# A change to a kernel

A Trainium2 kernel in raw Bass. Each change is traced through the code before it is run; then its result is given, and at the end why.

## The inputs

From the reference program:

~~~python
D_MODEL = 1024
BATCH = 1
SEQ = 512
DEPTH = 2
DEC_BATCH = 8
DEC_SEQ = 16
PAST_LEN = 512
CHUNK = 64
MIX_WIDTH = D_MODEL
RET_HEADS = 4
RET_HEAD_DIM = 64
RET_WIDTH = RET_HEADS * RET_HEAD_DIM
FOX_HEADS = 8
FOX_HEAD_DIM = 64
FOX_WIDTH = FOX_HEADS * FOX_HEAD_DIM
CONV_DIM = MIX_WIDTH - RET_WIDTH - FOX_WIDTH
CONV_W = 3
FFN_CONV_W = 3
D_FF = 256 * ((8 * D_MODEL // 3 + 255) // 256)
FOX_QBLOCK = 128
ROPE_BASE = 10000.0
NORM_EPS = 1e-6
PROJ_SIZES = (RET_WIDTH,) * 4 + (FOX_WIDTH,) * 3 + (FOX_HEADS,) + (CONV_DIM,) * 3
PROJ_DIM = sum(PROJ_SIZES)
kernel_name = "hybrid_streaming_retention_fox_conv"
_drawn_inputs = setup_inputs
def setup_inputs(seed: int = 0) -> dict:
    key = jax.random.key(seed)
    ks = jax.random.split(key, 24)
    f32 = jnp.float32
    nrm = lambda k, shape, sc: jax.random.normal(k, shape, f32) * sc
    return {
        "x_prompt": nrm(ks[0], (BATCH, SEQ, D_MODEL), 1.0),
        "x_sample": nrm(ks[1], (DEC_BATCH, DEC_SEQ, D_MODEL), 1.0),
        "cache_fox_k": nrm(ks[2], (DEPTH, DEC_BATCH, PAST_LEN, FOX_HEADS, FOX_HEAD_DIM), 1.0),
        "cache_fox_v": nrm(ks[3], (DEPTH, DEC_BATCH, PAST_LEN, FOX_HEADS, FOX_HEAD_DIM), 1.0),
        "cache_fox_logf": jax.nn.log_sigmoid(jax.random.uniform(ks[4], (DEPTH, DEC_BATCH, PAST_LEN, FOX_HEADS), f32, 1.0, 6.0)),
        "state_ret": nrm(ks[5], (DEPTH, DEC_BATCH, RET_HEADS, RET_HEAD_DIM, RET_HEAD_DIM), 0.3),
        "state_conv": nrm(ks[6], (DEPTH, DEC_BATCH, CONV_W - 1, CONV_DIM), 1.0),
        "state_ffn_conv": nrm(ks[7], (DEPTH, DEC_BATCH, FFN_CONV_W - 1, D_FF), 1.0),
        "norm_mix": 1.0 + nrm(ks[8], (DEPTH, D_MODEL), 0.02),
        "w_in": nrm(ks[9], (DEPTH, D_MODEL, PROJ_DIM), D_MODEL ** -0.5),
        "ret_gn_gain": 1.0 + nrm(ks[10], (DEPTH, RET_WIDTH), 0.02),
        "fox_q_gain": 1.0 + nrm(ks[11], (DEPTH, FOX_HEADS, FOX_HEAD_DIM), 0.02),
        "fox_k_gain": 1.0 + nrm(ks[12], (DEPTH, FOX_HEADS, FOX_HEAD_DIM), 0.02),
        "fox_f_bias": jax.random.uniform(ks[13], (DEPTH, FOX_HEADS), f32, 1.0, 6.0),
        "conv_w": nrm(ks[14], (DEPTH, CONV_W, CONV_DIM), CONV_W ** -0.5),
        "w_out": nrm(ks[15], (DEPTH, MIX_WIDTH, D_MODEL), MIX_WIDTH ** -0.5),
        "norm_ffn": 1.0 + nrm(ks[16], (DEPTH, D_MODEL), 0.02),
        "w_gate": nrm(ks[17], (DEPTH, D_MODEL, D_FF), D_MODEL ** -0.5),
        "w_up": nrm(ks[18], (DEPTH, D_MODEL, D_FF), D_MODEL ** -0.5),
        "ffn_conv_w": nrm(ks[19], (DEPTH, FFN_CONV_W, D_FF), FFN_CONV_W ** -0.5),
        "w_down": nrm(ks[20], (DEPTH, D_FF, D_MODEL), D_FF ** -0.5),
    }
def setup_inputs(seed=0):
    import zlib
    import numpy as np
    out = dict(_drawn_inputs(seed))
    spreads = {}
    factors = {'ret_gn_gain': 6.532, 'fox_q_gain': 8.0, 'fox_k_gain': 2.873}
    for name, (base, spread) in spreads.items():
        noise = np.random.default_rng([zlib.crc32(name.encode()), seed]).standard_normal(out[name].shape)
        drawn = base * np.exp(spread * noise) if base else spread * noise
        out[name] = __import__('jax').numpy.asarray(drawn.astype(out[name].dtype))
    for name, factor in factors.items():
        out[name] = (out[name] * factor).astype(out[name].dtype)
    return out
~~~

## The kernel

This version passes the check below. Parts that the changes do not touch are left out, as marked.

~~~python
from contextlib import ExitStack
import numpy as np
import concourse.bass as bass
from concourse import mybir
F32 = mybir.dt.float32
F32R = mybir.dt.float32r
BF16 = mybir.dt.bfloat16
ACT = mybir.ActivationFunctionType
ALU = mybir.AluOpType
X = mybir.AxisListType.X
P = 128
D = 1024
KT = D // P
SEQ, NB, NS, PAST = 512, 8, 16, 512
NTOK = SEQ + NB * NS
TT = NTOK // P
# ... lines 17 to 21 left out
DFF = 2816
PAIRS = DFF // 256
# ... lines 24 to 27 left out
HALF = NTOK // 2
# ... lines 29 to 31 left out
NLAST = 2 + NB * 2
NCT = 2 + DFF // P
NEG = -1e30
SLOTS = 3
FL, CC, CH, CB, WO, G0 = 4, 22, 24, 26, 28, 36
C0 = 2
SLABS = G0 + 4 + 6 * (PAIRS - 1) + 2
LOOP0 = G0 + 4
DLAST = SLABS - 2
EV = 16
EV_LAST = LOOP0 + EV * (PAIRS - 1)
# ... lines 43 to 89 left out
class Banks:
# ... lines 91 to 101 left out
        for _, bank in jobs:
            per[bank] += 1
        self.per = per
        for key, bank in jobs:
# ... lines 106 to 110 left out
        bank, before, per = self.jobs[key]
        v = l * self.n[bank] + (before + 1)
        return v if per is None else v + it * per[bank]
    def bank(self, key):
        return self.jobs[key][0]
    def wait_room(self, eng, key, l, it=None):
        eng.wait_ge(self.free[self.bank(key)], self.count(key, l, it))
    def wait_full_before(self, eng, key, l, it=None):
        eng.wait_ge(self.full[self.bank(key)], self.count(key, l, it) - 1)
    def wait_full(self, eng, key, l, it=None):
        eng.wait_ge(self.full[self.bank(key)], self.count(key, l, it))
    def wait_taken(self, eng, key, l, it=None):
        eng.wait_ge(self.free[self.bank(key)], self.count(key, l, it) + 1)
    def wait_all_taken(self, eng, keys, l):
        last = {self.bank(key): key for key in sorted(keys, key=lambda key: self.jobs[key][1])}
        for key in last.values():
# ... lines 127 to 141 left out
    o = 0
    for qb in qbs:
        yield qb, o, P * (qb + 1)
        o += P * (qb + 1)
def fox_stat(n, i, par):
    hp, j = divmod(n, 3)
# ... lines 148 to 153 stand in the diff
        ("c2", "S4", "B22"), ("a4", "A22", "T4"))
WINO_BANKS = {"g": {"a": 0, "b": 1, "c": 2}, "u": {"a": 3, "b": 2, "c": 1}}
WINO_OUT = {"a1": (0, 0), "b1": (0, 0), "c1": (1, 1), "a3": (1, 1), "a2": (0, 1), "c2": (0, 1), "a4": (1, 0)}
WINO_SUMS = (("S1", 1), ("S2", 2), ("S3", 4), ("S4", 5))
RING = (2, 3, 4, 5, 6, 7, 8, 0, 1)
def wino_event(kind, i):
# ... lines 160 to 171 left out
    if 1 <= n <= NB:
        jobs += [(("pt", n - 1), 6), (("so", n - 1), 5)]
    if n >= 1:
        jobs.append((("po", n), 7))
    return jobs
# ... lines 177 to 183 stand in the diff
        for g in range(2):
            j(("hT", 0, t, g), (2 * t + g) % 3)
    cb = chunk_banks()
    def chunk(c):
        for t in range(TT):
# ... lines 189 to 199 left out
    for n, (hp, jb) in enumerate(ret_units()):
# ... lines 201 to 224 left out
    for n, (hp, qbs) in enumerate(fox_units()):
# ... lines 226 to 229 left out
    for n, (hp, qbs) in enumerate(fox_units()):
# ... lines 231 to 239 left out
    for t in range(TT):
        for g in range(2):
            j(("hT", 1, t, g), 4 + (2 * t + g) % 4)
    for i in range(4):
        j(("g", "pro", i // 2, i % 2), i)
    for i in range(4):
# ... lines 246 to 252 stand in the diff
    return [(0, HALF, 0)] if half == 0 else [(0, SEQ - HALF, HALF), (SEQ - HALF, HALF, None)]
def build(nc, a):
    with ExitStack() as ctx:
        sems = {}
        def sem(name):
            sems[name] = ctx.enter_context(nc.semaphore(name))
            return sems[name]
        bank = [ctx.enter_context(nc.psum_tensor(f"bank{i}", [P, 512], F32)) for i in range(8)]
        B = Banks([sem(f"full{i}") for i in range(8)], [sem(f"free{i}") for i in range(8)])
# ... lines 262 to 292 left out
        hhi = own("hhi", [P, KT, NTOK], F32R)
        hlo = own("hlo", [P, KT, NTOK], F32R)
        taps = own("taps", [P, NCT, NTAP])
        last = own("last", [P, NCT, NLAST])
# ... lines 297 to 309 left out
        (fqg, fkg, gng, t2f, qbd) = region(
            [("fqg", [P, FW], F32), ("fkg", [P, FW], F32), ("gng", [P, RW], F32)],
            [("t2f", [P, 4, HALF], F32)],
# ... lines 313 to 317 left out
        (fqT, fkT, fv, h11, h12, guhi, gulo, gact, t2h, t2l, s1, s2) = region(
            [("fqT", [P, 4, NTOK], F32), ("fkT", [P, 4, NTOK], F32), ("fv", [P, TT, FW], F32)],
            [("h11", [P, 4, HALF], F32), ("h12", [P, 4, HALF], F32)],
            [("guhi", [P, 2, NTOK], F32R), ("gulo", [P, 2, NTOK], F32R), ("gact", [P, 2, NY], F32),
             ("t2h", [P, 4, HALF], F32R), ("t2l", [P, 4, HALF], F32R), ("s1", [P, 512], F32), ("s2", [P, 512], F32)])
        (gs, t4h) = region([("gs", [P, TT, RW], F32)], [("t4h", [P, 4, HALF], F32R)])
        (rT, kw, rv, decp, decs, s0, kb, kT, vb, _, pTf, _, ycv, rows, gpad, gu, _, lrows, t4l, s3, s4, _, _, _, h21, h22,
         _, _, _, xhi, xlo) = region(
# ... lines 326 to 331 left out
            [("gpad", [P, 2, PADDED], F32), ("gu", [P, 2, NTOK], F32), ("gap", [P, 512], F32),
             ("lrows", [NLAST, CW + DFF], F32), ("t4l", [P, 4, HALF], F32R), ("s3", [P, 512], F32), ("s4", [P, 512], F32)],
            [("by_gpad", [P, 2, PADDED], F32), ("by_gu", [P, 2, NTOK], F32), ("by_gap", [P, 512], F32),
             ("h21", [P, 4, HALF], F32), ("h22", [P, 4, HALF], F32)],
            [("by_gpad2", [P, 2, PADDED], F32), ("by_gu2", [P, 2, NTOK], F32), ("by_gap2", [P, 512], F32),
             ("xhi", [P, 3, 512], F32R), ("xlo", [P, 3, 512], F32R)])
        (upad, ccs, t3h, t3l, kbo, flr, vm, gnd, gnsq, _, roT, lc, lcd, lexp, nct) = region(
            [("upad", [P, 2, PADDED], F32), ("ccs", [P, 2, NTOK], F32)],
            [("t3h", [P, 4, HALF], F32R), ("t3l", [P, 4, HALF], F32R)],
# ... lines 341 to 347 left out
        (xn, t1h, t1l, tA, n2, n1, ptr, rso, qw, pf, ps, pTs, ob) = region(
            [("xn", [P, 2, D], F32)],
            [("t1h", [P, 4, HALF], F32R), ("t1l", [P, 4, HALF], F32R)],
# ... lines 351 to 358 left out
        t_full = {"T1": h11, "T2": t2f, "T3": h12, "T4": h21}
        t_hi_lo = {"B11": (hhi[:, 0:4, 0:HALF], hlo[:, 0:4, 0:HALF]), "B21": (hhi[:, 4:8, 0:HALF], hlo[:, 4:8, 0:HALF]),
                   "B22": (hhi[:, 4:8, HALF:], hlo[:, 4:8, HALF:]), "T1": (t1h, t1l), "T2": (t2h, t2l),
                   "T3": (t3h, t3l), "T4": (t4h, t4l)}
        def part(hi, s):
            main, extra = (whi, xhi) if hi else (wlo, xlo)
# ... lines 365 to 403 left out
        h_hi = sem("h_hi")
# ... lines 405 to 426 left out
        fss = sem("fss")
        frs = sem("frs")
        fn_ready = sem("fn_ready")
        k_stored = [sem(f"k_stored{i}") for i in range(2)]
        stores = sem("stores")
# ... lines 432 to 437 stand in the diff
        q_ready = sem("q_ready")
        smax = sem("smax")
        u_last = sem("u_last")
        gpad_hist = sem("gpad_hist")
        gconv = sem("gconv")
        gsilu = sem("gsilu")
        gu_hi = sem("gu_hi")
        gu_ready = sem("gu_ready")
        glast = sem("glast")
        t_sum = sem("t_sum")
        t_hi = sem("t_hi")
# ... lines 449 to 454 stand in the diff
        def mark(first, n, key):
            for s_ in range(first, first + n - 1):
                used_index[s_] = len(used_index)
            final[first + n - 1] = key
        mark(0, 4, ("c", 0, TT - 1))
# ... lines 460 to 466 left out
        mark(G0, 2, ("g", "pro", 1, 1))
        mark(G0 + 2, 2, ("u", "pro", 1, 1))
# ... lines 469 to 485 left out
        LOADS = [UNTIL_LOOP[s] + PER_TURN[s] * (PAIRS - 1) + (s > 0) for s in range(SLOTS)]
# ... lines 487 to 489 left out
        def wait_loaded_loop(eng, j, l, it):
            if j == 5:
                eng.wait_ge(up1_in, it * 16 + 16 * (l * (PAIRS - 1) + 1))
# ... lines 493 to 495 left out
        def nth(n, l, more=1):
            return l * EVENTS + (n if n < DLAST else EV_LAST + n - DLAST) + more
# ... lines 498 to 501 left out
        def nth_sum(kind, i, l, it):
            return it * 8 + (l * 8 * (PAIRS - 1) + (0 if kind == "g" else 4) + i + 1)
# ... lines 504 to 507 left out
        def forget_part(n, lo_):
            k = 4 * (n - FL)
            return wfl[:, k:k + 4, lo_, :]
# ... lines 511 to 520 left out
        def _(sp):
# ... lines 522 to 533 left out
            def slab_src(n, l):
# ... lines 535 to 543 left out
                if n < G0:
                    c, i = divmod(n - WO, 4)
                    return w_tile(a["w_out"], l, 2 * i, 2, 512 * c, 512)
                w, i = (a["w_gate"], n - G0) if n < G0 + 2 else (a["w_up"], n - G0 - 2)
# ... lines 548 to 551 left out
            def down_src(l, it, c):
                v = a["w_down"][bass.ds(l, 1), bass.ds(it * 256, 256) if it is not None else
                                slice((PAIRS - 1) * 256, DFF), :]
# ... lines 555 to 574 left out
            for l in range(DEPTH):
# ... lines 576 to 660 left out
                def ffn_loads(it, further):
                    for j, e in ((3, 4), (4, 6)):
                        load(LOOP0 + j, l, ffn_src(j, it), (e, it))
                    for j, e in ((2, 7), (0, 8), (1, 13)) if further else ():
                        load(LOOP0 + j, l, ffn_src(j, it + 1), (e, it))
                    if further:
# ... lines 667 to 677 left out
                with sp.Fori(0, PAIRS - 2) as it:
                    ffn_loads(it, True)
                ffn_loads(PAIRS - 2, False)
                for c, e in ((0, 8), (1, 13)):
                    load(DLAST + c, l, down_src(l, None, c), (e, PAIRS - 2))
                if l + 1 < DEPTH:
                    B.wait_full(sp, ("g", "loop", "a4"), l, PAIRS - 2)
                    apart(sp)
                    wait_lo(sp, 15, l, PAIRS - 2)
                    apart(sp)
                    first_loads(l + 1, l + 1)
                for g in range(2, 6):
                    B.wait_taken(sp, ("last", g), l)
                    apart(sp)
                sp.wait_ge(gu_ready, l * PAIRS + PAIRS)
                apart(sp)
                for k_, (p_, s_), c0, c1 in ((0, ("p_conv", "s_conv"), 0, CW), (1, ("p_ffn", "s_ffn"), CW, CW + DFF)):
                    sp.dma_start(a[p_][bass.ds(l, 1)].rearrange("o b w c -> (o b w) c"), lrows[0:2, c0:c1]).then_inc(stores, 16)
                    sp.dma_start(a[s_][bass.ds(l, 1)].rearrange("o b w c -> (o b w) c"), lrows[2:18, c0:c1]).then_inc(stores, 16)
# ... lines 697 to 710 left out
        def _(pool):
# ... lines 712 to 724 left out
            def norm(which, l):
                for t in range(TT):
                    pool.wait_ge(sumsq, l * (2 * TT) + which * TT + t + 1)
                    apart(pool)
                    rsqrt(SS + t, VAR + t, RS + t, 1, 1.0 / D, rstd)
            for l in range(DEPTH):
                norm(0, l)
# ... lines 732 to 773 left out
                for ft in range(2):
                    pool.tensor_copy(last[:, ft, 0:2], upad[:, ft, SEQ:SEQ + 2])
                    pool.tensor_copy(last[:, ft, 2:18].rearrange("p (b w) -> p b w", b=NB),
# ... lines 777 to 798 left out
                norm(1, l)
# ... lines 800 to 809 left out
                def ffn_last(c):
                    for f in range(2):
                        lp = last[:, bass.ds(c + f, 1), :] if not isinstance(c, int) else last[:, c + f:c + f + 1, :]
# ... lines 813 to 833 left out
                pool.wait_ge(gconv, l * (2 * PAIRS) + 2)
                apart(pool)
                ffn_last(2)
                def ffn_side(it, further):
                    ffn_pads(it * 2 + 4)
                    weight_sums("u", it, it)
                    pool.wait_ge(gconv, it * 2 + (l * (2 * PAIRS) + 4))
                    apart(pool)
                    ffn_last(it * 2 + 4)
                    if further:
                        weight_sums("g", it + 1, it)
                with pool.Fori(0, PAIRS - 2) as it:
                    ffn_side(it, True)
                ffn_side(PAIRS - 2, False)
        @block.scalar
        def _(act):
            split_to = [0]
            def split(n, l):
                wait_loaded(act, n, l)
                if n in (FL, FL + 1):
                    act.activation(forget_part(n, 0), forget_raw(n), ACT.Copy).then_inc(hi_split, 1)
                    return
                act.activation(whi[:, slot(n), 0:width(n)], raw[:, slot(n), 0:width(n)], ACT.Copy).then_inc(hi_split, 1)
            def upto(n, l):
                while split_to[0] <= n:
                    if split_to[0] >= SLOTS or l == 0:
                        wait_used(act, split_to[0] - SLOTS, l)
                    elif split_to[0] == 0:
                        B.wait_full(act, ("u", "loop", "a4"), l - 1, PAIRS - 2)
                    else:
                        B.wait_full(act, ("d", "end", split_to[0] - 1, TT - 1), l - 1)
                    split(split_to[0], l)
                    split_to[0] += 1
            def part_hi(kind, i, l, it):
# ... lines 868 to 874 left out
                act.activation(by_k(part(True, wino_block(kind, i))), src, ACT.Copy).then_inc(hi_split, 1)
# ... lines 876 to 887 left out
            def down_hi(c, l, it):
                wait_loaded_loop(act, 2 + c, l, it)
                act.activation(whi[:, c, :], raw[:, slot(LOOP0 + 2 + c), :], ACT.Copy).then_inc(hi_split, 1)
            def norm(which, l, splits):
                def rounded(t):
                    for g in range(2):
                        B.wait_full(act, ("hT", which, t, g), l)
# ... lines 895 to 900 stand in the diff
                        upto(1, l)
                    if t < TT:
                        act.wait_ge(x_in[t], 16)
                        act.wait_ge(x_done, l * (2 * TT) + (which * TT + TT + t + 1))
                        if t >= 2:
                            B.wait_full(act, ("hT", which, t - 2, 1), l)
# ... lines 907 to 912 stand in the diff
            act.activation(xn[:, 1, 0:1], mhalf[:, 0:1], ACT.Square)
            for l in range(DEPTH):
                split_to[0] = 0
                def evac(key, out, l, it=None, view=None):
                    B.wait_full(act, key, l, it)
                    src = bank[B.bank(key)][:, :] if view is None else view(bank[B.bank(key)])
                    act.activation(out, src, ACT.Copy).then_inc(B.free[B.bank(key)], 1)
                def quad(b):
                    return b[:, :].rearrange("p (c n) -> p c n", c=4)
                norm(0, l, {0: 0, 1: 2} if l == 0 else {0: 0, 2: 1, 3: 2})
# ... lines 923 to 927 left out
                for half in range(2):
                    evac(("fl", half), flr[:, half * HALF:(half + 1) * HALF], l, view=lambda b: b[0:2 * FH, 0:HALF])
                upto(C0 + 6, l)
                def silu_tile(t):
# ... lines 932 to 934 left out
                    act.activation(rv[:, t, :], bk[:, 0:256], ACT.Copy).then_inc(B.free[B.bank(("c", 1, t))], 1)
                def turned(name, dst, n, l):
                    for t in range(TT):
                        if name == "rt" and t == TT - 1:
                            for t_ in range(2):
                                silu_tile(t_)
# ... lines 941 to 978 left out
                act.activation(ncp[0:104, :], bank[B.bank("cs")][0:104, :], ACT.Copy, scale=-1.0).then_inc(nct_ready, 1)
                B.wait_full(act, "cc", l)
                bk = bank[B.bank("cc")]
                act.activation(ncc[0:64, :], bk[0:64, :], ACT.Copy, scale=-1.0)
                act.activation(nct[64:128, :], bk[64:128, :], ACT.Copy, scale=-1.0).then_inc(nct_ready, 1)
                act.wait_ge(wcn_ready, l + 1)
                act.activation(ncn[0:64, :], wcn[0:64, :], ACT.Copy)
                act.activation(wcnh[64:128, :], wcn[64:128, :], ACT.Copy).then_inc(nct_ready, 1)
                upto(k_ + 4, l)
                act.wait_ge(nc_ready, l + 1)
                for i in range(4):
                    ft, half = i // 2, i % 2
                    evac(("cc_", ft, half), ccs[:, ft, half * HALF:(half + 1) * HALF], l, view=lambda b: b[:, 0:HALF])
# ... lines 992 to 994 left out
                def tokens_hi(g):
                    w_ = 256 if g < 2 else P
                    B.wait_full(act, ("orT", g), l)
                    act.activation(hhi[:, 0:2, 256 * g:256 * g + w_],
                                   bank[B.bank(("orT", g))][:, :].rearrange("p (r c) -> p r c", r=2)[:, :, 0:w_],
                                   ACT.Copy).then_inc(cat_hi, 1)
                for n in range(NU + 3):
# ... lines 1002 to 1014 left out
                    if n < NU:
                        hp, qbs = units[n]
                        act.wait_ge(nmax, l * NU + n + 1)
                        for par in range(2):
                            key = ("fs", n, par)
                            for i, (qb, o, N) in enumerate(fox_offsets(qbs)):
# ... lines 1021 to 1024 left out
                        if n == 5:
                            B.wait_taken(act, ("cb_", 1, 1), l)
                            act.activation(hhi[:, 6:8, :], oc[:, :, :], ACT.Copy).then_inc(cat_hi, 1)
# ... lines 1028 to 1031 left out
                    if n >= 3 and n % 3 == 2:
                        key = ("fo", n // 3 - 1)
                        B.wait_full(act, key, l)
                        act.activation(hhi[:, 1 + n // 3, 0:SEQ], bank[B.bank(key)][:, :], ACT.Copy).then_inc(cat_hi, 1)
                def step(n):
# ... lines 1037 to 1041 left out
                    if n < NB:
                        act.wait_ge(smax, l * NB + n + 1)
                        o = SB + 8 * (n % 2)
                        for key, c0, n_, acc in ((("ss", n), 0, 512, 3), (("sn", n), 512, P, 4)):
                            act.activation(ps[:, n % 2, c0:c0 + n_], bank[B.bank(key)][:, 0:n_], ACT.Exp, bias=col(o + 2),
                                           accum_out=col(o + acc)).then_inc(B.free[B.bank(key)], 1)
                for n in range(STEPS):
                    step(n)
# ... lines 1050 to 1056 stand in the diff
                        B.wait_full(act, key, l)
                        for c0, c1, t0 in token_pieces(half):
                            src = bank[B.bank(key)][:, c0:c1]
                            if t0 is None:
                                ins = act.activation(gpad[:, ft, 2 + SEQ:].rearrange("p (b s) -> p b s", b=NB)[:, :, 2:],
                                                     src.rearrange("p (b s) -> p b s", b=NB), ACT.Copy)
                            else:
                                ins = act.activation(gpad[:, ft, 2 + t0:2 + t0 + c1 - c0], src, ACT.Copy)
# ... lines 1065 to 1069 left out
                def t_high(i):
                    name = f"T{i}"
                    act.wait_ge(t_sum, l * 4 + i)
                    act.activation(t_hi_lo[name][0][:, :, :], t_full[name][:, :, :], ACT.Copy).then_inc(t_hi, 1)
                def first_tap(ft, nth_):
                    act.wait_ge(gpad_hist, nth_ + (l * PAIRS + 1))
                    act.activation(gact[:, ft, 0:NY], gpad[:, ft, 0:NY], ACT.Copy,
# ... lines 1077 to 1080 left out
                upto(G0 + 3, l)
# ... lines 1082 to 1088 left out
                for i in range(4):
                    if i == 2:
                        wait_used(act, G0 + 2, l)
                    part_hi("g", i, l, 0)
                silu(l * (2 * PAIRS))
# ... lines 1094 to 1098 left out
                def copied(kind, name, it):
# ... lines 1100 to 1102 left out
                    for c0, c1, t0 in token_pieces(half):
                        src = bank[B.bank(key)][:, c0:c1]
                        if t0 is None:
                            out = (gpad[:, ft, 2 + SEQ:].rearrange("p (b s) -> p b s", b=NB)[:, :, 2:] if kind == "g"
                                   else gu[:, ft, SEQ:].rearrange("p (b s) -> p b s", b=NB))
                            ins = act.activation(out, src.rearrange("p (b s) -> p b s", b=NB), ACT.Copy)
                        else:
                            out = gpad[:, ft, 2 + t0:2 + t0 + c1 - c0] if kind == "g" else gu[:, ft, t0:t0 + c1 - c0]
                            ins = act.activation(out, src, ACT.Copy)
                    ins.then_inc(B.free[B.bank(key)], 1)
                def pair(it, further):
                    act.wait_ge(glast, it + (l * PAIRS + 1))
                    copied("g", "a1", it)
                    act.wait_ge(gu_done, it + (l * PAIRS + 1))
                    act.activation(guhi[:, :, :], gu[:, :, :], ACT.Copy).then_inc(gu_hi, 1)
# ... lines 1118 to 1129 left out
                    silu(it * 2 + (l * (2 * PAIRS) + 2), [0])
                    up_hi(5, l, it)
                    silu(it * 2 + (l * (2 * PAIRS) + 2), [1])
                    up_hi(6, l, it)
                    if further:
# ... lines 1135 to 1145 left out
                    else:
                        copied("u", "a1", it)
                        copied("u", "c1", it)
                        B.wait_full(act, ("u", "loop", "a2"), l, it)
                        split(DLAST, l)
                        copied("u", "a2", it)
                        B.wait_full(act, ("u", "loop", "a3"), l, it)
                        split(DLAST + 1, l)
# ... lines 1154 to 1161 stand in the diff
                                   ACT.Copy).then_inc(B.free[B.bank(("last", g))], 1)
        @block.vector
        def _(dve):
            split_to = [0]
            def split(n, l):
                dve.wait_ge(hi_split, nth(n, l))
                if n in (FL, FL + 1):
                    dve.tensor_tensor(forget_part(n, 1), forget_raw(n), forget_part(n, 0).bitcast(F32),
                                      ALU.subtract).then_inc(lo_split, 1)
                    return
                s_, w_ = slot(n), width(n)
                dve.tensor_tensor(wlo[:, s_, 0:w_], raw[:, s_, 0:w_], whi[:, s_, 0:w_].bitcast(F32),
                                  ALU.subtract).then_inc(lo_split, 1)
            def upto(n, l):
                while split_to[0] <= n:
                    split(split_to[0], l)
# ... lines 1178 to 1189 left out
            def lo(out, full_, hi):
                return dve.tensor_tensor(out, full_, hi.bitcast(F32), ALU.subtract)
            def norm(which, l, splits, before=lambda t: None):
                def remainder(t):
                    for g in range(2):
                        key = ("hT", which, t, g)
                        dve.wait_ge(h_hi, l * (4 * TT) + which * (2 * TT) + 2 * t + g + 1)
                        lo(hlo[:, 4 * g:4 * g + 4, t * P:(t + 1) * P],
                           bank[B.bank(key)][:, :].rearrange("p (k n) -> p k n", k=4),
                           hhi[:, 4 * g:4 * g + 4, t * P:(t + 1) * P]).then_inc(B.free[B.bank(key)], 1)
                for t in range(TT + 1):
                    before(t)
                    if l == 0 and which == 0 and t == 1:
                        remainder(0)
                        upto(1, l)
                    if t < TT:
                        if t == 0:
                            dve.wait_ge(gains_in, l * 32 + 16 * (which + 1))
                        dve.wait_ge(rstd, l * (2 * TT) + which * TT + t + 1)
                        dve.scalar_tensor_tensor(out=xn[:, t % 2, :], in0=x[:, t, :], scalar=col(RS + t), in1=gains[:, :],
                                                 op0=ALU.mult, op1=ALU.mult).then_inc(xn_ready, 1)
                    if t > 1 or t == 1 and (l > 0 or which > 0):
                        remainder(t - 1)
                    if t in splits:
                        upto(splits[t], l)
            def heads(ap, n=FH):
                return ap.rearrange("p (h d) -> p h d", h=n)
            def add_last(t, l):
                for c in range(2):
                    key = ("d", "end", c, t)
# ... lines 1220 to 1232 left out
            for l in range(DEPTH):
                split_to[0] = 0
                def complete_last(t):
                    for t_ in (0, 1) if t == 0 else range(t + 1, min(t + 2, TT)):
                        add_last(t_, l - 1)
                if l == 0:
                    norm(0, l, {0: 0, 1: 2})
                else:
                    norm(0, l, {0: 0, 2: 1, 3: 2}, complete_last)
# ... lines 1242 to 1286 left out
                for n, (hp, jb) in enumerate(ret_units()):
# ... lines 1288 to 1428 left out
                lo(ncn[64:128, :], wcn[64:128, :], wcnh[64:128, :]).then_inc(nc_ready, 1)
# ... lines 1430 to 1432 left out
                def mul_bank(out_of, key, other):
                    ft, half = key[-2:]
                    for c0, c1, t0 in token_pieces(half):
                        src = bank[B.bank(key)][:, c0:c1]
                        t1 = None if t0 is None else t0 + c1 - c0
# ... lines 1438 to 1469 left out
                def fox_max(n):
                    for par in range(2):
                        B.wait_full(dve, ("fs", n, par), l)
                        for i, (qb, o, N) in enumerate(fox_offsets(units[n][1])):
# ... lines 1474 to 1476 left out
                def fox_scale(m):
# ... lines 1478 to 1483 left out
                    for par in range(2):
                        for i, (qb, o, N) in enumerate(fox_offsets(qbs)):
# ... lines 1486 to 1492 left out
                def heads_lo(hp):
                    key = ("fo", hp)
                    dve.wait_ge(cat_hi, l * HIS + (2 + hp if hp < 3 else 8))
                    lo(hlo[:, 2 + hp, 0:SEQ], bank[B.bank(key)][:, :],
                       hhi[:, 2 + hp, 0:SEQ]).then_inc(B.free[B.bank(key)], 1)
                def tokens_lo(g):
# ... lines 1499 to 1501 left out
                    lo(hlo[:, 0:2, 256 * g:256 * g + w_], bank[B.bank(key)][:, :].rearrange("p (r c) -> p r c", r=2)[:, :, 0:w_],
                       hhi[:, 0:2, 256 * g:256 * g + w_]).then_inc(B.free[B.bank(key)], 1)
# ... lines 1504 to 1514 left out
                for n in range(2, NU + 3):
# ... lines 1516 to 1521 left out
                    if n == 6:
                        dve.wait_ge(cat_hi, l * HIS + 1)
                        lo(hlo[:, 6:8, :], oc[:, :, :], hhi[:, 6:8, :]).then_inc(cat_lo, 1)
# ... lines 1525 to 1574 left out
                lo(hlo[:, 2:6, SEQ:], os_[:, :, :], hhi[:, 2:6, SEQ:]).then_inc(cat_lo, 1)
# ... lines 1576 to 1581 left out
                    add(("wo", 0, t), 0, t)
                    if t == 1:
                        upto(WO + 6, l)
                upto(WO + 7, l)
                def complete(t):
                    for t_ in (0, 1) if t == 0 else range(t + 1, min(t + 2, TT)):
# ... lines 1588 to 1594 stand in the diff
                    hi, lo_ = t_hi_lo[f"T{i}"]
                    lo(lo_[:, :, :], t_full[f"T{i}"][:, :, :], hi[:, :, :]).then_inc(t_lo, 1)
                def other_taps(ft, nth_):
                    dve.wait_ge(tap_first, nth_ * 2 + (l * 2 * PAIRS + ft + 1))
                    for j in (1, 2):
                        ins = dve.scalar_tensor_tensor(out=gact[:, ft, :], in0=gpad[:, ft, j:j + NY], scalar=ftap[:, ft, j:j + 1],
                                                       in1=gact[:, ft, :], op0=ALU.mult, op1=ALU.add)
# ... lines 1602 to 1633 stand in the diff
                    part_lo("g", i, l, 0)
                dve.drain()
                dve.wait_ge(gsilu, l * (2 * PAIRS) + 2)
                for i in range(4):
                    key = ("u", "pro", i // 2, i % 2)
                    B.wait_full(dve, key, l)
                    mul_bank(plain(gu), key, conv_out(gact)).then_inc(B.free[B.bank(key)], 1)
                dve.drain().then_inc(gu_done, 1)
                down_lo(0, l, 0)
                def added(kind, name, it):
                    key = (kind, "loop", name)
                    ft, half = WINO_OUT[name]
                    out_of = in_padded(gpad) if kind == "g" else plain(gu)
                    B.wait_full(dve, key, l, it)
                    for c0, c1, t0 in token_pieces(half):
                        src = bank[B.bank(key)][:, c0:c1]
                        t1 = None if t0 is None else t0 + c1 - c0
                        out = out_of(ft, t0, t1)
# ... lines 1652 to 1658 stand in the diff
                    B.wait_taken(dve, ("g", "loop", "a1"), l, it)
                    added("g", "b1", it)
                    part_lo("u", 1, l, it)
                    B.wait_taken(dve, ("g", "loop", "c1"), l, it)
                    added("g", "a3", it)
                    part_lo("u", 2, l, it)
# ... lines 1665 to 1667 left out
                    other_taps(0, it + 1)
# ... lines 1669 to 1674 left out
                    other_taps(1, it + 1)
# ... lines 1676 to 1680 left out
                        down_add(n)
                    dve.drain()
                    def gate_lo(i):
                        if further:
                            part_lo("g", i, l, it + 1)
                    for i in range(3):
# ... lines 1687 to 1692 stand in the diff
                    gate_lo(4)
                    B.wait_taken(dve, ("u", "loop", "a2"), l, it)
                    added("u", "c2", it)
                    gate_lo(5)
                    dve.drain()
                    dve.wait_ge(gsilu, it * 2 + (l * (2 * PAIRS) + 4))
                    for out_of, in_of, ft, t0, t1 in ((plain(gu), conv_out(gact), 0, 0, SEQ),
                                                      (plain(gu), conv_out(gact), 1, HALF, SEQ),
# ... lines 1701 to 1706 stand in the diff
                    dve.tensor_tensor(gu[:, 1, 0:HALF], bank[B.bank(key)][:, 0:HALF], gact[:, 1, 0:HALF],
                                      ALU.mult).then_inc(B.free[B.bank(key)], 1)
# ... lines 1709 to 1722 stand in the diff
        @block.tensor
        def _(pe):
            ident = K("ident")
            identb = maskb[:, 0:P]
            def mm(out, lhsT, rhs, start, stop):
# ... lines 1728 to 1736 left out
            def wait_h(which, l, t):
                for g in range(2):
                    B.wait_taken(pe, ("hT", which, t, g), l)
            def tm_slab(n, i, last_, acts, nk, kbase, keys, l, tiles=range(TT)):
                ready(n, l)
                s_ = slot(n)
                hi, lo_ = acts
                for t in tiles:
# ... lines 1745 to 1747 left out
                    for k in range(nk):
                        ts = slice(t * P, t * P + P)
                        ins = mm3(out, hi[:, kbase + k, ts], lo_[:, kbase + k, ts], whi[:, s_, 512 * k:512 * k + 512],
# ... lines 1751 to 1755 left out
            def fm_job(n0, keys, l, parts=(0, 1)):
                for i in parts:
                    ready(n0 + i, l)
                    s_ = slot(n0 + i)
                    for key in keys:
                        ft, half = key[-2:]
                        out = bank[B.bank(key)][:, 0:HALF]
                        if i == 0:
                            B.wait_room(pe, key, l)
                        for k in range(4):
                            ws = slice(256 * k + P * ft, 256 * k + P * ft + P)
                            ts = slice(half * HALF, half * HALF + HALF)
                            ins = mm3(out, whi[:, s_, ws], wlo[:, s_, ws], hhi[:, 4 * i + k, ts], hlo[:, 4 * i + k, ts],
# ... lines 1769 to 1775 left out
                if parts[0][1].shape[0] < P:
                    apart(pe)
                for dst, src in parts:
                    ins = pe.transpose(dst, src, ident[0:src.shape[0], 0:src.shape[0]])
                fill(ins, key)
# ... lines 1781 to 1786 stand in the diff
                        transposes(key, [(bk[:, k * P:k * P + P], xn[:, t % 2, (4 * g + k) * P:(4 * g + k + 1) * P])
                                         for k in range(4)], l)
                    after(t)
            def turn(name, src, t, l):
                key = (name, t)
                bk = bank[B.bank(key)]
                transposes(key, [(bk[:, k * P:k * P + P], src[:, k * P:k * P + P]) for k in range(4)], l)
            def down_end(t, l):
                for c in range(2):
                    tm_slab(DLAST + c, 0, True, (guhi, gulo), 2, 0, [("d", "end", c, t_) for t_ in range(TT)], l, tiles=[t])
            def chunk0(i, l, tiles=range(TT)):
                tm_slab(i, i, i == 3, (hhi, hlo), 2, 2 * i, [("c", 0, t) for t in range(TT)], l, tiles=tiles)
            def chunk(c, l, name, ready_):
                for i, t0, t1, t in CHUNK_PARTS:
                    tm_slab(C0 + 4 * c + i, i, i == 3, (hhi, hlo), 2, 2 * i, [("c", c, t_) for t_ in range(TT)], l,
# ... lines 1802 to 1808 left out
            for l in range(DEPTH):
                def first_slabs(t):
                    if l > 0 and t < 2:
                        down_end(3 + t, l - 1)
                    for t_ in ((0,) if l == 0 else ()) if t == 0 else () if t == 1 else (0, 1) if l > 0 and t == 2 else (t - 1,):
                        wait_h(0, l, t_)
                        for i in range(2):
                            chunk0(i, l, [t_])
                norm(0, l, first_slabs)
# ... lines 1818 to 1825 left out
                for half in range(2):
                    key = ("fl", half)
                    B.wait_room(pe, key, l)
                    ts = slice(half * HALF, half * HALF + HALF)
                    for k in range(KT):
                        for h_ in (hhi, hlo):
                            ins = mm(bank[B.bank(key)][0:2 * FH, 0:HALF], wfl[:, k, :, :].rearrange("p s n -> p (s n)"),
                                     h_[:, k, ts], k == 0 and h_ is hhi, k == KT - 1 and h_ is hlo)
# ... lines 1834 to 1840 left out
                def chunk2(i, tiles, l):
                    tm_slab(C0 + 8 + i, i, i == 3, (hhi, hlo), 2, 2 * i, [("c", 2, t) for t in range(TT)], l, tiles=tiles)
# ... lines 1843 to 1926 left out
                for hp in range(2):
                    for b in range(NB):
                        c0 = hp * P + b * NS
                        for par in range(2):
                            r0 = 64 * par
                            ins = mm(out[r0:r0 + 64, c0:c0 + NS], s0[r0:r0 + 64, hp, b * HD:(b + 1) * HD],
# ... lines 1933 to 1979 left out
                for n in range(NU + 3):
                    if n < NU:
# ... lines 1982 to 1985 left out
                        for i, (qb, o, N) in enumerate(fox_offsets(qbs)):
# ... lines 1987 to 2007 left out
                    if 2 <= n < NU + 2:
# ... lines 2009 to 2011 left out
                        for i in range(nb):
# ... lines 2013 to 2015 left out
                            transposes(key, [(bk[:, j * P:(j + 1) * P], pf[:, m % 3, par, k * P:(k + 1) * P])
                                             for j, (par, k) in enumerate(blocks)], l)
# ... lines 2018 to 2087 left out
                def out_slab(n, l, tiles=range(TT)):
                    c, i = divmod(n, 4)
                    tm_slab(WO + n, i, i == 3, (hhi, hlo), 2, 2 * i, [("wo", c, t) for t in range(TT)], l, tiles=tiles)
# ... lines 2091 to 2107 left out
                def gate_part(i, half):
                    fm_job(G0, [("g", "pro", ft, half) for ft in range(2)], l, parts=(i,))
                def first_half(t):
                    if t < 2:
                        out_end(3 + t)
                    if t == TP - 1:
                        for t_ in range(TP - 1):
                            wait_h(1, l, t_)
                    if t >= TP - 1:
                        gate_part(t - (TP - 1), 0)
                norm(1, l, first_half)
                for t in (TP - 1, TS):
# ... lines 2120 to 2125 stand in the diff
                        key = (kind, "loop", name)
                        if tokens in t_full:
                            pe.wait_ge(t_lo, l * 4 + int(tokens[1]))
                        wait_lo(pe, wino_event(kind, i), l, it)
                        B.wait_room(pe, key, l, it)
                        out = bank[B.bank(key)][:, 0:HALF]
                        s_ = wino_block(kind, i)
                        hi, lo_ = t_hi_lo[tokens]
                        for k in range(4):
                            ws = slice(P * k, P * k + P)
                            ins = mm3(out, part(True, s_)[:, ws], part(False, s_)[:, ws], hi[:, k, :], lo_[:, k, :],
                                      k == 0 and name[1] == "1", k == 3)
                        fill(ins, key)
                def down(it):
                    pe.wait_ge(gu_ready, it + (l * PAIRS + 1))
                    for c in range(2):
                        wait_lo(pe, 7 + c, l, it)
                        for t in range(TT):
# ... lines 2144 to 2146 left out
                            for k in range(2):
                                s_ = (RING[7 + k] if c == 0 else RING[k])
                                ins = mm3(bank[B.bank(key)][:, :], guhi[:, k, ts], gulo[:, k, ts], part(True, s_),
                                          part(False, s_), k == 0, k == 1)
                            fill(ins, key)
                with pe.Fori(0, PAIRS - 1) as it:
# ... lines 2153 to 2155 left out
                pe.wait_ge(glast, l * PAIRS + PAIRS)
                for g in range(6):
                    bk = bank[B.bank(("last", g))]
                    transposes(("last", g), [(bk[0:NLAST, k * P:(k + 1) * P], last[:, 4 * g + k, :]) for k in range(4)], l)
                pe.wait_ge(gu_ready, l * PAIRS + PAIRS)
# ... lines 2161 to 2177 left out
    arrays.update(c_tables=c_tables, c_decay=c_decay, c_masks=c_masks.astype(ml_dtypes.bfloat16))
# ... lines 2179 to 2186 left out
~~~

## The check

Each version is built for the chip and then run in the instruction-level simulator with its race detector on. The run must end, and the outputs must be finite and agree with the reference within bounds. A version can fail by a data race, a semaphore race, a deadlock, NaN or inf, wrong values, a read of memory that it has not written, or a refusal by the build. The simulator fills memory that was never written with NaN and refuses most reads of bytes that still belong to an earlier tile. The race detector takes semaphore waits and drains, with what follows from them, as order. Queue order serves between TensorE's matmuls and transposes, except in the row-tile case below; on another engine it does not order a compute instruction's write after an earlier compute instruction's read, whatever the distance. It also counts as data races, when nothing orders them, two engines on one PSUM bank and 32-partition quadrant, reads included; two matmuls from different row tiles of one tiling mode into one bank and quadrant; and two Pool instructions in which different Q7 cores both read or both write the same 16 partitions, the cores being counted from each operand's start partition. A wait on an engine's compute instruction covers its earlier compute instructions. Most reads of SBUF or PSUM bytes last written under another tensor's name are refused, padding included.

## Change 1, to the kernel above

~~~diff
--- before.py
+++ after.py
@@ -148,6 +148,8 @@
     return 8 * hp + 2 * ((0, 1, 3)[j] + i) + par
 def fox_banks_t(qbs):
     return 1 if qbs == (1,) else 2
+LAST_BANKS = (0, 1, 2, 4, 5, 6)
+END_BANKS = (3, 7, 0, 1, 2, 4, 5, 6, 3, 7)
 D_BANKS = (4, 5, 6, 7, 4, 5, 6, 7, 4, 5)
 U_BANKS = (6, 7, 4, 5)
 WINO = (("a1", "A11", "B11"), ("c1", "S1", "T1"), ("a2", "S2", "T2"), ("b1", "A12", "B21"), ("a3", "S3", "T3"),
@@ -177,7 +179,7 @@
 def down_jobs():
     return [(("d", "loop", nc, t), D_BANKS[5 * nc + t]) for nc in range(2) for t in range(TT)]
 def end_jobs():
-    return [(("d", "end", nc, t), 3 + (2 * t + nc) % 5) for t in range(TT) for nc in range(2)]
+    return [(("d", "end", nc, t), END_BANKS[2 * t + nc]) for t in range(TT) for nc in range(2)]
 def plan_banks(banks):
     j = banks.job
     for t in range(TT):
@@ -246,7 +248,7 @@
         j(("u", "pro", i // 2, i % 2), U_BANKS[i])
     banks.loop(PAIRS - 1, wino_jobs("g") + down_jobs() + wino_jobs("u"))
     for g in range(6):
-        j(("last", g), g % 4)
+        j(("last", g), LAST_BANKS[g])
     for key, b in end_jobs():
         j(key, b)
 def token_pieces(half):
@@ -432,6 +434,7 @@
         hist_u = sem("hist_u")
         u_ready = sem("u_ready")
         cat_hi = sem("cat_hi")
+        h_full = sem("h_full")
         cat_lo = sem("cat_lo")
         nmax = sem("nmax")
         pnorm = sem("pnorm")
@@ -449,6 +452,8 @@
         t_lo = sem("t_lo")
         s_sum = sem("s_sum")
         gu_done = sem("gu_done")
+        gu_first = sem("gu_first")
+        gu_hi_end = sem("gu_hi_end")
         tap_first = sem("tap_first")
         used_index = {}
         final = {}
@@ -895,6 +900,13 @@
                         act.activation(hhi[:, 4 * g:4 * g + 4, t * P:(t + 1) * P],
                                        bank[B.bank(("hT", which, t, g))][:, :].rearrange("p (k n) -> p k n", k=4),
                                        ACT.Copy).then_inc(h_hi, 1)
+                def second_half(t):
+                    c0 = max(HALF - t * P, 0)
+                    for g, out in enumerate((h12, h22)):
+                        ins = act.activation(out[:, :, t * P + c0 - HALF:(t + 1) * P - HALF],
+                                             bank[B.bank(("hT", which, t, g))][:, :].rearrange("p (k n) -> p k n", k=4)[:, :, c0:],
+                                             ACT.Copy)
+                    ins.then_inc(h_full, 1)
                 for t in range(TT + 1):
                     if l == 0 and which == 0 and t == 1:
                         rounded(0)
@@ -907,6 +919,9 @@
                         act.activation(xn[:, t % 2, :], x[:, t, :], ACT.Square, accum_out=col(SS + t)).then_inc(sumsq, 1)
                     if t > 1 or t == 1 and (l > 0 or which > 0):
                         rounded(t - 1)
+                    if which == 1 and t >= TT - 1:
+                        for t_ in (2, 3) if t < TT else (4,):
+                            second_half(t_)
                     if t in splits:
                         upto(splits[t], l)
             act.wait_ge(pool_const, 1)
@@ -1050,7 +1065,7 @@
                 B.wait_taken(act, ("po", STEPS - 1), l)
                 act.activation(hhi[:, 2:6, SEQ:], os_[:, :, :], ACT.Copy).then_inc(cat_hi, 1)
                 upto(G0 - 1, l)
-                norm(1, l, {0: G0, 2: G0 + 1, 3: G0 + 2})
+                norm(1, l, {0: G0, 3: G0 + 1, 4: G0 + 2})
                 def gate(*parts):
                     for ft, half in parts:
                         key = ("g", "pro", ft, half)
@@ -1154,8 +1169,10 @@
                 with act.Fori(0, PAIRS - 2) as it:
                     pair(it, True)
                 pair(PAIRS - 2, False)
+                act.wait_ge(gu_first, l + 1)
+                act.activation(guhi[:, 0, :], gu[:, 0, :], ACT.Copy).then_inc(gu_hi_end, 1)
                 act.wait_ge(gu_done, l * PAIRS + PAIRS)
-                act.activation(guhi[:, :, :], gu[:, :, :], ACT.Copy).then_inc(gu_hi, 1)
+                act.activation(guhi[:, 1, :], gu[:, 1, :], ACT.Copy).then_inc(gu_hi_end, 1)
                 for g in range(6):
                     B.wait_full(act, ("last", g), l)
                     act.activation(lrows[:, g * 512:(g + 1) * 512], bank[B.bank(("last", g))][0:NLAST, :],
@@ -1588,7 +1605,7 @@
                         add(("wo", 1, t_), 1, t_)
                         dve.drain().then_inc(x_done, 1)
                 def whole(out, b):
-                    hi, lo_ = t_hi_lo[b] if b != "B12" else (hhi[:, 0:4, HALF:], hlo[:, 0:4, HALF:])
+                    hi, lo_ = t_hi_lo[b]
                     return dve.tensor_tensor(out[:, :, :], hi.bitcast(F32), lo_.bitcast(F32), ALU.add)
                 def t_low(i):
                     dve.wait_ge(t_hi, l * 4 + i)
@@ -1602,32 +1619,27 @@
                         if j == 1:
                             dve.drain()
                     ins.then_inc(gconv, 1)
-                def completed(t):
-                    complete(t)
-                    if t == TT:
-                        dve.drain()
-                        whole(h11, "B11")
-                        whole(h21, "B21")
-                norm(1, l, {0: G0, 2: G0 + 1, 3: G0 + 2}, completed)
+                norm(1, l, {0: G0, 3: G0 + 1, 4: G0 + 2}, complete)
                 dve.drain()
-                whole(h12, "B12")
+                whole(h11, "B11")
+                whole(h21, "B21")
+                dve.wait_ge(h_full, l * 3 + 3)
                 dve.drain()
                 dve.tensor_tensor(h11[:, :, :], h12[:, :, :], h11[:, :, :], ALU.subtract).then_inc(t_sum, 1)
-                whole(h22, "B22")
                 dve.drain()
                 dve.tensor_tensor(t2f[:, :, :], h22[:, :, :], h11[:, :, :], ALU.subtract).then_inc(t_sum, 1)
                 upto(G0 + 3, l)
                 dve.tensor_tensor(h12[:, :, :], h22[:, :, :], h12[:, :, :], ALU.subtract).then_inc(t_sum, 1)
                 dve.drain()
                 dve.tensor_tensor(h21[:, :, :], h21[:, :, :], t2f[:, :, :], ALU.subtract).then_inc(t_sum, 1)
-                for ft in range(2):
-                    other_taps(ft, 0)
                 t_low(1)
                 for i in range(2):
                     part_lo("g", i, l, 0)
                 t_low(2)
                 for i in range(2, 4):
                     part_lo("g", i, l, 0)
+                for ft in range(2):
+                    other_taps(ft, 0)
                 t_low(3)
                 t_low(4)
                 for i in range(4, 7):
@@ -1652,7 +1664,7 @@
                         ins = dve.tensor_tensor(out, out, by_batch(src) if t0 is None else src, ALU.add)
                     ins.then_inc(B.free[B.bank(key)], 1)
                 def pair(it, further):
-                    dve.wait_ge(gu_hi, it + (l * PAIRS + 1))
+                    dve.wait_ge(gu_hi, it + (l * (PAIRS - 1) + 1))
                     lo(gulo[:, :, :], gu[:, :, :], guhi[:, :, :]).then_inc(gu_ready, 1)
                     down_lo(1, l, it)
                     part_lo("u", 0, l, it)
@@ -1687,6 +1699,8 @@
                         gate_lo(i)
                     B.wait_taken(dve, ("u", "loop", "a1"), l, it)
                     added("u", "b1", it)
+                    if not further:
+                        split(DLAST, l)
                     gate_lo(3)
                     B.wait_taken(dve, ("u", "loop", "c1"), l, it)
                     added("u", "a3", it)
@@ -1701,6 +1715,8 @@
                                                       (plain(gu), conv_out(gact), 0, None, None),
                                                       (plain(gu), conv_out(gact), 1, None, None)):
                         dve.tensor_tensor(out_of(ft, t0, t1), out_of(ft, t0, t1), in_of(ft, t0, t1), ALU.mult)
+                    if not further:
+                        dve.drain().then_inc(gu_first, 1)
                     gate_lo(6)
                     key = ("u", "loop", "a4")
                     B.wait_full(dve, key, l, it)
@@ -1709,14 +1725,14 @@
                     dve.drain().then_inc(gu_done, 1)
                     if further:
                         down_lo(0, l, it + 1)
-                    else:
-                        split(DLAST, l)
-                        split(DLAST + 1, l)
                 with dve.Fori(0, PAIRS - 2) as it:
                     pair(it, True)
                 pair(PAIRS - 2, False)
-                dve.wait_ge(gu_hi, l * PAIRS + PAIRS)
-                lo(gulo[:, :, :], gu[:, :, :], guhi[:, :, :]).then_inc(gu_ready, 1)
+                for ft in range(2):
+                    dve.wait_ge(gu_hi_end, l * 2 + ft + 1)
+                    ins = lo(gulo[:, ft, :], gu[:, ft, :], guhi[:, ft, :])
+                ins.then_inc(gu_ready, 1)
+                split(DLAST + 1, l)
                 if l + 1 == DEPTH:
                     for t in range(TT):
                         add_last(t, l)
@@ -1781,6 +1797,8 @@
             def norm(which, l, after):
                 for t in range(TT):
                     pe.wait_ge(xn_ready, l * (2 * TT) + which * TT + t + 1)
+                    if which == 1 and t == 4:
+                        pe.wait_ge(h_full, l * 3 + 1)
                     for g in range(2):
                         key = ("hT", which, t, g)
                         bk = bank[B.bank(key)]
@@ -2120,6 +2138,7 @@
                     wait_h(1, l, t)
                 for i in range(2):
                     gate_part(i, 1)
+                pe.wait_ge(h_full, l * 3 + 3)
                 fm_job(G0 + 2, [("u", "pro", i // 2, i % 2) for i in range(4)], l)
                 def products(kind, it):
                     for i, (name, _, tokens) in enumerate(WINO):
~~~

### Trace

1. Hunks in order.
- `LAST_BANKS`, `END_BANKS`, `end_jobs`, `plan_banks`: new PSUM banks for the `last` and `d end` jobs.
- New semaphores `h_full`, `gu_first`, `gu_hi_end`.
- ACT `second_half(t)`: copies banks `("hT", 1, t, g)` into h12 and h22 and increments h_full. It is called at t=4 for tiles 2 and 3, and at t=5 for tile 4.
- Splits of `norm(1)` move from {0,2,3} to {0,3,4} on ACT and DVE.
- ACT end of layer: guhi is written in two halves, on gu_hi_end.
- DVE: `whole` no longer builds h12/h22. h11/h21 come after the norm, then there is a wait on h_full. `other_taps` moves later.
- DVE pair: the gu_hi count changes, `split(DLAST)` moves earlier, gu_first is added, gulo is made in two halves, and `split(DLAST+1)` comes last.
- PE: h_full waits in `norm` at t=4 and before the `u pro` job.

2. Banks of `last` and `end`. `last` uses 0,1,2,4,5,6. The `end` pairs per tile are t0: 3,7; t1: 0,1; t2: 2,4; t3: 5,6; t4: 3,7. Can an end tile collide with the next layer's `hT 0`, on banks (2t+g)%3? hT t=0 takes 0,1, and `before(0)` on DVE takes end tiles 0 and 1 before the xn write of t=0. hT t=1 takes 2,0, and `before(1)` takes end tile 2 before xn t=1. PE issues `down_end(3)` and `down_end(4)` in `first_slabs`, before any chunk0 of layer l>0. Jobs carry static counts and PE goes through `wait_room`, so the order agrees.

3. gu_hi. Each of the 10 loop turns in a layer increments it once, and the tail increment has gone to gu_hi_end. The DVE wait `it + (l * (PAIRS - 1) + 1)` runs 1..10 at l=0 and 11..20 at l=1, which matches. gu_hi_end gives 2 per layer, and DVE waits for l*2+1 and l*2+2, which also match. gu_first is 1 per layer, because `pair(PAIRS - 2, False)` alone has `further` false.

4. Does the early `split(DLAST)` on DVE wait in a circle? It needs ACT's `split(DLAST, l)`, which follows `copied("u","a1")`, `copied("u","c1")` and the full of u a2. PE issues u in the order a1, c1, a2, b1. DVE has already passed `added("u","b1")`, so those products are complete. ACT waits there for nothing that DVE does later, so there is no cycle. The wlo overwrite inherits the wait on a2 through hi_split.

5. Does the early guhi half overwrite data in use? `guhi[:, 0, :]` was read by `down(it)` of the last turn and by DVE's `lo` into gulo. gu_first comes after DVE has waited for u products, and the printed PE loop body (lines 2153 to 2155) is left out, so its order against `down` cannot be read in full. The job list `wino_jobs("g") + down_jobs() + wino_jobs("u")` puts down before u, and DVE's wait on u b1's full covers PE's earlier reads. This is consistent.

6. h_full counts. Tiles 2, 3, 4 add three per layer. PE at t=4 waits for l*3+1, the read of tile 2 from banks 4,5, since hT 1 uses 4+(2t+g)%4: t0 4,5; t1 6,7; t2 4,5; t3 6,7; t4 4,5. PE then overwrites 4,5 with tile 4. ACT reaches `second_half(2)` at t=4 after `rounded(3)`, which needs only PE's tile 3, so no cycle arises. The `u pro` job on banks 6,7,4,5 waits for l*3+3, so PE never writes a bank while ACT still reads it.

7. Extents. HALF is 320. Tile 2 starts at 256, so c0=64 and the destination is 0:64. Tile 3 gives 64:192 and tile 4 gives 192:320. Each source slice `[:, :, c0:]` has the same width, and h12/h22 are completely written before DVE reads them. `h_full >= l*3+3` orders those reads.

8. Now the other reader of the same banks. Who orders ACT's `second_half` against DVE's `remainder`? DVE does `dve.wait_ge(h_hi, ...+ 2 * t + g + 1)`, then reads `bank[B.bank(key)]` and increments `B.free`. The h_hi increment comes from ACT's `rounded(t)`, so that earlier read is ordered before DVE's. `second_half(t)` then reads the bank a second time and carries no wait of its own.

9. Trace tile 3, banks 6 and 7. ACT at t=4 issues `rounded(3)` g=0 and g=1, raising h_hi by 7 and 8 within this norm, then `second_half(2)`, then `second_half(3)` at once. DVE at t=4 runs `remainder(3)`, released by those same h_hi values, and reads banks 6 and 7 on all 128 partitions. Between `rounded(3)` and `second_half(3)` ACT has no wait on free or on any other DVE increment. DVE does not wait for h_full until after the norm. The two reads are therefore unordered.

10. Could an earlier ACT wait cover tile 2? At t=4 ACT waits on x_done for tile 4, and DVE raises that in `before(3)`, ahead of `remainder(2)` in its own t=3 turn. `rounded(3)` waits for PE's tile 3, which needs xn_ready for t=3. That is also issued ahead of `remainder(2)`, and banks 6,7 need only `remainder(1)`. `upto(G0+1)` at t=3 waits on loads and PE use. Nothing orders `remainder(2)`, so tile 2 on banks 4,5 is exposed as well.

11. Tile 4 repeats this: at t=5, `rounded(4)` is followed directly by `second_half(4)` while DVE starts `remainder(4)` on banks 4,5. The Trainium skill's PSUM page says that two engines on one bank and quadrant collide, reads against reads included. The check counts this as a data race.

12. Remaining places. `other_taps` moves behind the t_low steps on DVE and still waits on tap_first. ACT's order around t_high and first_tap lies partly in left-out lines. The h12 bytes overlay fqT, whose readers precede the x_done chain.

13. Weighing. Bank plans, counts and waits close. The open fault is ACT's second read of the hT banks beside DVE's remainder read, with neither waiting for the other. It arises in layer 0's second norm, with no order on any schedule. No earlier deadlock or refusal was found. The forecast is a data race, as a PSUM bank conflict between ACT and DVE.

Verdict before the run: it fails with a data race (chance of passing: 6 in 100).

### Result

The version failed with a data race.

~~~text
PsumBankConflict: PSUM bank conflict (core 0): Activation READ(bank4) and the earlier DVE READ(bank4) both use PSUM bank 4, partitions 0-31, and nothing orders them: the earlier instruction is DVE instruction #378 and engine Activation is only synchronized with DVE instructions through #377.
Prior Instruction I-3971 : DVE TensorTensor wait:S[h_hi]>=15 out=[dt.float32r@hlo_56_set+256:[[5120, 128], [640, 4], [1, 128]]] in=[dt.float32@bank4_set:[[512, 128], [1, 512]], dt.float32@hhi_55_set+256:[[5120, 128], [640, 4], [1, 128]]] op=AluOpType.subtract  update:S[free4]++1
Current Instruction I-2119 : ACT Activation out=[dt.float32@h12_86_set:[[1280, 128], [320, 4], [1, 64]]] in=[dt.float32@bank4_set+64:[[512, 128], [128, 4], [1, 64]], 0, 1, 0] func=ActivationFunctionType.Copy 
~~~

## Trying a fix

Step 10 found this fault: h_hi>=15 and hlo+256 make DVE #378 `remainder(2)`, g=0, on bank4; the Activation READ into h12, 64 columns wide, is `second_half(2)`. A repair must make each second read wait for DVE's free increment, for tiles 3 and 4 too (steps 9 and 11).

~~~diff
--- before.py
+++ after.py
@@ -904,4 +904,5 @@
                     c0 = max(HALF - t * P, 0)
                     for g, out in enumerate((h12, h22)):
+                        B.wait_taken(act, ("hT", which, t, g), l)
                         ins = act.activation(out[:, :, t * P + c0 - HALF:(t + 1) * P - HALF],
                                              bank[B.bank(("hT", which, t, g))][:, :].rearrange("p (k n) -> p k n", k=4)[:, :, c0:],
~~~

`remainder` increments free at its read of each bank, so `wait_taken` puts ACT's second read behind it for all three tiles. DVE's remainders need only `rounded` of the same tile, which ACT issues first, so no cycle appears. Later free increments on banks 4 to 7 follow PE work held by h_full. The remaining risk is a hidden second fault in the moved taps, the early h12 and h22 writes or the new end banks, where some lines are left out. Chance of passing: 82 in 100.

The patched version passed the check.

The pass confirms the order for all three tiles in the simulator; the patched version was not run on a chip. The patch cures the fault. It gives up overlap: ACT's `upto(G0 + 2)` now stands behind `remainder(3)`. The forecast's "need only `rounded` of the same tile" is false: in DVE's queue `remainder(3)` also stands behind the rstd wait for tile 4, which needs ACT's Square. ACT issues that earlier too, so no cycle appears. The try's "must" is also too strong: any other chain of waits that orders the two reads of each bank would remove the conflict.

## Why change 1 failed

The deciding rule is in the check: two engines on one bank and quadrant race, reads included. The Trainium skill's PSUM page agrees: a ScalarE read beside a VectorE read raised the collision error on every execute and mostly returned wrong data. A chip would meet the same fault wherever the reads overlap in time (not run). Before the change, `whole` built h12 and h22 from SBUF, so ACT read each bank only once, ahead of DVE.

The trace in hindsight. The forecast of the trace was right. Steps 8 and 10 decided it: ACT's second read has no wait of its own, and no chain reaches `remainder(2)`. Step 9 led with tile 3, while the message reports tile 2, which step 10 called "exposed as well". Step 12 is wrong that `other_taps` moves behind the t_low steps: the diff puts it behind `t_low(1)` and `t_low(2)` but ahead of `t_low(3)` and `t_low(4)`. In step 9, h_hi rises to 7 and 8 within the norm, not by them. Neither touches the verdict. The failing run shows the tile-2 pair at g=0; tiles 3 and 4 were not reported, and the code gives them the same gap. The patched version's pass agrees, in the simulator only, with the conclusions of steps 2 to 7. Step 5 rested partly on the left-out PE loop body, step 10's remark on `upto(G0+1)` on the left-out `wait_used`, and step 12's "whose readers precede the x_done chain" was not shown.

To carry over. When a change adds a second reader of a PSUM bank on another engine, check that a wait, or a chain of waits, orders the two reads one way or the other; two unordered reads in one bank and quadrant count as a conflict. Waiting for the first reader's own release of the bank, as here, is one way.
